# A change to a kernel

A Trainium2 kernel in raw Bass. Each change is traced through the code before it is run; then its result is given, and at the end why.

## The inputs

From the reference program:

~~~python
D_MODEL = 1024
BATCH = 1
SEQ = 256
DEPTH = 2
HEAD_DIM = 64
MIX_WIDTH = D_MODEL
DIFF_WIDTH = MIX_WIDTH // 2
DIFF_HEADS = DIFF_WIDTH // (2 * HEAD_DIM)
SWA_WIDTH = MIX_WIDTH - DIFF_WIDTH
SWA_Q_HEADS = SWA_WIDTH // HEAD_DIM
SWA_KV_HEADS = 2
SWA_GROUP = SWA_Q_HEADS // SWA_KV_HEADS
WINDOW = 128
BLOCK = 128
D_FF = ((8 * D_MODEL // 3 + 127) // 128) * 128
ROPE_THETA = 10000.0
ALPHA = (2.0 * DEPTH) ** 0.25
BETA = (8.0 * DEPTH) ** -0.25
LN_EPS = 1e-5
RMS_EPS = 1e-5
DQ = DIFF_HEADS * 2 * HEAD_DIM
DK = DIFF_HEADS * 2 * HEAD_DIM
DV = DIFF_HEADS * 2 * HEAD_DIM
SQ = SWA_Q_HEADS * HEAD_DIM
SK = SWA_KV_HEADS * HEAD_DIM
SV = SWA_KV_HEADS * HEAD_DIM
IN_COLS = DQ + DK + DV + SQ + SK + SV
CHUNK = 64
D_A = D_MODEL // 2
S5_H = 16
S5_G = D_A // S5_H
S5_P = 64
DT_MIN = 1e-3
DT_MAX = 1e-1
D_B = D_MODEL - D_A
POOL_WINDOWS = (2, 4, 8, 16)
POOL_GROUPS = len(POOL_WINDOWS)
POOL_C = D_B // POOL_GROUPS
SB_HEADS = 16
SB_HEAD_DIM = D_MODEL // SB_HEADS
TOP_K = 2
def setup_inputs(seed=0):
    out = dict(first_inputs(seed))
    for name, value in second_inputs(seed + 1).items():
        if name != "x":
            out[name + "_2"] = value
    return out
def setup_inputs(seed=0):
    import zlib
    import numpy as np
    out = dict(_drawn_inputs(seed))
    spreads = {}
    factors = {'swa_sink': 8.0,
     's5_lambda_re_2': 8.0,
     's5_b_im_2': 2.894,
     's5_c_re_2': 2.69,
     's5_c_im_2': 3.368,
     'ln_ffn_g_2': 3.963}
    for name, (base, spread) in spreads.items():
        noise = np.random.default_rng([zlib.crc32(name.encode()), seed]).standard_normal(out[name].shape)
        drawn = base * np.exp(spread * noise) if base else spread * noise
        out[name] = jnp.asarray(drawn.astype(out[name].dtype))
    for name, factor in factors.items():
        out[name] = (out[name] * factor).astype(out[name].dtype)
    return out
~~~

## The kernel

This version passes the check below. Parts that the changes do not touch are left out, as marked.

~~~python
import math
from contextlib import ExitStack, contextmanager
import numpy as np
import concourse.bass as bass
from concourse import mybir
ALU = mybir.AluOpType
ACT = mybir.ActivationFunctionType
F32 = mybir.dt.float32
F32R = mybir.dt.float32r
I32 = mybir.dt.int32
AX_X = mybir.AxisListType.X
P = 128
T = 256
TT = T // P
D = 1024
KD = D // P
DEPTH = 2
# ... lines 18 to 20 left out
UNIT = 2048
RAW = 6
ALPHA = (2.0 * DEPTH) ** 0.25
LN_EPS = 1e-5
RMS_EPS = 1e-5
HD = 64
# ... lines 27 to 31 left out
N_EXPERTS = 16
# ... lines 33 to 40 left out
STICK_UNITS = 16
PLE_UNITS = 5
# ... lines 43 to 49 stand in the diff
STREAM_AT = 16512
PLE = 256
G5, P5, H5 = 32, 64, 16
S5_TILES = G5 * P5 // P
CHUNK = 4
# ... lines 55 to 57 left out
SLOTS = 64
# ... lines 59 to 68 left out
WORK_AT = 171968
IDENT_AT = 155776
MASKS_AT = 157664
CAUSAL_AT = 160736
# ... lines 73 to 78 stand in the diff
        self.engine, self.n, self.term = engine, {}, {}
    def __call__(self, sem, k=1):
        self.n[id(sem)] = self.n.get(id(sem), 0) + k
        return self.n[id(sem)] + self.term.get(id(sem), 0)
    def ahead(self, sem, k):
        return self.n.get(id(sem), 0) + k + self.term.get(id(sem), 0)
    @contextmanager
    def loop(self, rounds, per_round):
        start = {id(s): self.n.get(id(s), 0) for s, _ in per_round}
        before = dict(self.n)
        with self.engine.Fori(0, rounds) as i:
            self.term = {id(s): i * k for s, k in per_round}
            yield i
        for s, k in per_round:
            assert self.n.get(id(s), 0) - start[id(s)] == k, (s, k, self.n.get(id(s), 0) - start[id(s)])
            self.n[id(s)] = start[id(s)] + rounds * k
        for key, n in self.n.items():
            assert key in start or n == before.get(key), "a semaphore waited for, but not named"
        self.term = {}
def program(nc, a, out):
    with ExitStack() as ctx:
# ... lines 100 to 103 left out
        def sem(name):
            return ctx.enter_context(nc.semaphore(name))
# ... lines 106 to 131 left out
        before = sb("before", [P, N_EXPERTS, N_EXPERTS])
        half_pi = sb("half_pi", [P, 1])
        position = sb("position", [P, TT], I32)
        work = nc.alloc_sbuf_tensor_at("work", [P, 14336], F32, offset=WORK_AT)
        slot_mem = nc.alloc_sbuf_tensor_at("slot_mem", [P, 13600], F32R, offset=WORK_AT)
        lo = [nc.alloc_sbuf_tensor_at(f"w_lo{i}", [P, UNIT], F32R, offset=STREAM_AT + 4 * UNIT * i) for i in range(RAW)]
        late = [nc.alloc_sbuf_tensor_at(f"late{i}", [P, UNIT], F32, offset=STREAM_AT + 4 * UNIT * (RAW + i))
# ... lines 139 to 144 stand in the diff
        ident = ident_r[:, :].bitcast(F32)
        swa_far = nc.alloc_sbuf_tensor_at("swa_far", [P, TT, T], F32R, offset=MASKS_AT + 8 * TT * HD)
        causal_far = nc.alloc_sbuf_tensor_at("causal_far", [P, P + 2], F32R, offset=CAUSAL_AT)
        y_pair, h_pair = ([ctx.enter_context(nc.psum_tensor(name, [P, TT, 512], F32)) for name in names]
                          for names in (("y0", "y1"), ("hh",)))
        y_bank = [[y_pair[c][:, t, :] for c in range(2)] for t in range(TT)]
        h_bank = [h_pair[0][:, t, :] for t in range(TT)]
        score = [h_pair[0], y_pair[1]]
        turn_pair = ctx.enter_context(nc.psum_tensor("turn", [P, TT, 512], F32))
        turn_bank = [turn_pair[:, t, :] for t in range(TT)]
        unit_loaded = [sem(f"unit_loaded{i}") for i in range(RAW)]
# ... lines 156 to 178 left out
        tile_taken = sem("tile_taken")
        dve_link = sem("dve_link")
# ... lines 181 to 207 left out
        fresh_ready = sem("fresh_ready")
        taken_ready = sem("taken_ready")
        w_ready = sem("w_ready")
# ... lines 211 to 247 left out
        overflow_known = sem("overflow_known")
        moe_first = [sem(f"moe_first{s}") for s in range(MOE_RING)]
# ... lines 250 to 255 stand in the diff
        gathered = [sem(f"gathered{l}") for l in range(DEPTH)]
        xe_ready = [sem(f"xe_ready{l}") for l in range(DEPTH)]
        gate_done = [sem(f"gate_done{l}") for l in range(DEPTH)]
        up_done = [sem(f"up_done{l}") for l in range(DEPTH)]
        silu_ready = [sem(f"silu_ready{l}") for l in range(DEPTH)]
        weighted_ready = [sem(f"weighted_ready{l}") for l in range(DEPTH)]
        weighted_turned = [sem(f"weighted_turned{l}") for l in range(DEPTH)]
        spread_ready = [sem(f"spread_ready{l}") for l in range(DEPTH)]
        ye_high = [sem(f"ye_high{l}") for l in range(DEPTH)]
        he_ready = [sem(f"he_ready{l}") for l in range(DEPTH)]
        he_turned = [sem(f"he_turned{l}") for l in range(DEPTH)]
        turned_ready = [sem(f"turned_ready{l}") for l in range(DEPTH)]
        down_done = [sem(f"down_done{l}") for l in range(DEPTH)]
        x_turned_again = [sem(f"x_turned_again{l}") for l in range(DEPTH)]
        xt_again = [sem(f"xt_again{l}") for l in range(DEPTH)]
        ye_ready = [sem(f"ye_ready{l}") for l in range(DEPTH)]
# ... lines 272 to 290 left out
        def wait_used(engine, l, p, i):
            engine.wait_ge(moe_used[l], EXPERT_UNITS * p + i + 1)
        @block.sync
        def _(sp):
            def units(at):
                return a["units"][bass.ds(at, 1)].rearrange("o p c -> (o p) c")
            def load_split(q, row):
                sp.dma_start(raw[q % RAW][:, :], a["units"][row]).then_inc(unit_loaded[q % RAW], 32)
# ... lines 299 to 303 left out
            with sp.Fori(0, rounds) as i:
                for s in range(RAW):
                    sp.wait_ge(unit_used, i * RAW + s + 1)
# ... lines 307 to 353 left out
        def carve(tensor, at, *dims):
            n = int(np.prod(dims))
            v = tensor[:, at:at + n]
            if len(dims) == 1:
                return v
            names = "abcd"[:len(dims)]
            return v.rearrange(f"p ({' '.join(names)}) -> p {' '.join(names)}",
                               **{k: d for k, d in zip(names[1:], dims[1:])})
# ... lines 362 to 379 left out
        after = carve(work, 8192 + 8 * ROW, 2, ROW)
# ... lines 381 to 423 left out
        ple_gate = carve(work, 0, TT, D)
# ... lines 425 to 429 left out
        r_rank = carve(work, 13736, TT, N_EXPERTS)
        r_sum = carve(work, 13768, TT)
        r_gt = carve(work, 5120, TT, N_EXPERTS, N_EXPERTS)
        r_eq = carve(work, 5632, TT, N_EXPERTS, N_EXPERTS)
        tri = carve(slot_mem, 13312, 2, P)
        chosen = carve(slot_mem, 13568, TT, N_EXPERTS)
        tri_ones = swa_mask[:, 0, :]
# ... lines 437 to 450 stand in the diff
        silu_all = carve(work, 4096, TT, D_EXPERT)
        he_all = carve(work, 5120, TT, D_EXPERT)
# ... lines 453 to 458 left out
        def _(pool):
# ... lines 460 to 463 left out
            def load(dst, src, to=const_loaded):
                pool.dma_start(dst, src, allow_slow_non_contiguous=True).then_inc(to, 16)
# ... lines 466 to 472 left out
            pool.memset(before[:, :, :], 1.0).then_inc(pool_link, 1)
            pool.wait_ge(pool_link, seen(pool_link))
            pool.affine_select(out=before[:, :, :], in_=before[:, :, :], compare_op=ALU.is_gt, fill=0.0, base=0,
                               pattern=[[1, N_EXPERTS], [-1, N_EXPERTS]], channel_multiplier=0).then_inc(before_made, 1)
# ... lines 477 to 507 left out
            for l in range(DEPTH):
# ... lines 509 to 525 left out
                    load(pool_mat, a["window_matrices"], pool_loaded)
                ln_rstd()
                if l < DEPTH - 1:
# ... lines 529 to 534 stand in the diff
            link(pool.memset(tri_ones, 1.0))
            link(pool.affine_select(out=tri_ones[:, 0:P], in_=tri_ones[:, 0:P], compare_op=ALU.is_ge, fill=0.0,
                                    base=0, pattern=[[1, P]], channel_multiplier=-1))
            pool.affine_select(out=tri_ones[:, 0:P], in_=tri_ones[:, 0:P], compare_op=ALU.not_equal,
                               fill=-ELSEWHERE, base=0, pattern=[[-1, P]], channel_multiplier=1)\
                .then_inc(const_made, 1)
            pool.wait_ge(st_ready, 4)
# ... lines 542 to 547 stand in the diff
            link(pool.memset(fresh, 0.0))
            for at in (P, ROW - 1):
# ... lines 550 to 555 stand in the diff
            for _ in range(times):
                pe.matmul(dst[:, 0:N_EXPERTS * N_EXPERTS], ident[:, :], before.rearrange("p a b -> p (a b)"), start=True, stop=True)
        def mm3(pe, dst, left, right, start, stop):
            pe.matmul(dst, left[0], right[0], start=start, stop=False)
            pe.matmul(dst, left[0], right[1], start=False, stop=False)
            return pe.matmul(dst, left[1], right[0], start=False, stop=stop)
        @block.tensor
        def _(pe):
# ... lines 564 to 628 left out
            def output(halves, cols):
                w = []
                def part(t, at):
# ... lines 632 to 701 left out
            def gated(ready, beside=None):
# ... lines 703 to 730 left out
                before = unit(2)
# ... lines 732 to 750 left out
            def hybrid(l):
# ... lines 752 to 770 left out
                def turn(i):
# ... lines 772 to 777 left out
                    for c in range(1 if i < 8 else 2):
                        src = p1[:, i % 2] if i < 8 else e1[:, i % 2, c]
# ... lines 780 to 783 left out
                def pv(i):
# ... lines 785 to 793 left out
                    for c in range(1 if i < 8 else 2):
                        if i < 8:
                            cols = slice((i // 2) * P, (i // 2 + 1) * P)
                            dst = y_bank[t][0][:, cols]
                        else:
                            head = 2 * ((i - 8) // 2) + c
                            dst = y_bank[t][0][:, head * HD:(head + 1) * HD]
# ... lines 801 to 832 left out
                part = output((0, 1), (1, 0))
# ... lines 834 to 851 left out
            def stick_breaking():
# ... lines 853 to 897 left out
                part = output((0, 1), (0, 1))
# ... lines 899 to 919 left out
            def s5_and_pool():
                first_tile([y_bank[t][0] for t in range(TT)])
                w_u = [unit(4) for _ in range(2)]
                def features(m):
                    if m >= 2:
                        pe.wait_ge(u_ready, m - 1)
                    dst = y_bank[m % 2][1][:, (m // 2) * T:(m // 2 + 1) * T]
# ... lines 927 to 966 left out
                def outputs(c):
                    if c >= 2:
                        pe.wait_ge(y_read, c - 1)
                    dst = turn_bank[c % 2]
# ... lines 971 to 1022 left out
                    w.append(unit(4))
                    four(y_bank[0][c][:, :], w[c], 0, 0, meanwhile=second_half if c == 0 else None, first=False, last=True,
                         meanwhile_at=2).then_inc(y_half, 1)
# ... lines 1026 to 1039 stand in the diff
                    for k in range(KD):
                        mm = mm3(pe, h_bank[0][0:N_EXPERTS, 0:T], (rw_hi[:, k, :], rw_lo[:, k, :]),
                                 (xt_hi[:, k, :], xt_lo[:, k, :]), k == 0, k == KD - 1)
# ... lines 1043 to 1068 left out
                for at, left, t, start, stop in products:
                    mm = pe.matmul(h_bank[0][:, at * N_EXPERTS:(at + 1) * N_EXPERTS], left, chosen[:, t], start=start,
# ... lines 1071 to 1073 left out
                for t in range(TT):
                    mm = four(y_bank[t][1][:, :], last, 1, t)
# ... lines 1076 to 1088 stand in the diff
                after, seen.n = seen.n, dict(before)
                with pe.Else():
                    whole_experts(l)
                for s in moe_first + moe_loaded:
                    assert seen.n.get(id(s)) == after.get(id(s))
            def moe_pair(l, s, first):
                loaded = (moe_first if first else moe_loaded)[s]
# ... lines 1096 to 1098 left out
                return [v.rearrange("p (k c) -> p k c", k=4) for v in halves(moe_slot(l, s, first))]
            def gathered_experts(l):
# ... lines 1101 to 1112 stand in the diff
                        if u == 0:
                            mm.then_inc(moe_used[l], 1)
                    mm.then_inc(done, 1)
                def turn_weighted(p):
                    pe.wait_ge(weighted_ready[l], seen(weighted_ready[l]))
                    for t in range(TT):
                        mm = pe.transpose(side_bank[:, t * P:(t + 1) * P], weighted[:, p, t, :], ident[:, :])
                        mm.then_inc((moe_used, weighted_turned)[t][l], 1)
                def turn_pair_of(release):
                    pe.wait_ge(he_ready[l], seen(he_ready[l]))
                    for k in range(4):
                        mm = pe.transpose(gate_bank[:, k * P:(k + 1) * P], he[:, k * P:(k + 1) * P], ident[:, :])
                        if release and k == 0:
                            mm.then_inc(moe_used[l], 1)
                    mm.then_inc(he_turned[l], 1)
                def down_pair(first, next_):
                    pe.wait_ge(turned_ready[l], seen(turned_ready[l]))
                    pe.wait_ge(spread_ready[l], seen(spread_ready[l]))
                    for c, dst in enumerate((up_bank, side_bank)):
                        w = moe_pair(l, 4 + c, first)
                        for k in range(4):
                            for b in range(2):
                                mm = pe.matmul(dst[half(b), :], turned[:, k, half(b)], w[b][:, k, :], start=k == 0, stop=k == 3)
                                if c == 1 and k == 0 and b == 0:
                                    mm.then_inc(moe_used[l], 1)
# ... lines 1138 to 1149 stand in the diff
                        for part in (ye_hi, ye_lo):
# ... lines 1151 to 1187 stand in the diff
                    keep_busy(pe, h_bank[0], 7)
            def whole_experts(l):
                banks = [(h_bank[0], turn_bank[1]), (h_bank[1], turn_bank[0])]
                def weights(e, s, begun):
                    return (moe_half if e % 2 else moe_pair)(l, s, not begun)[e % 2]
                def expert(e, begun=True, last=False):
                    odd, first = e % 2 == 1, e == 0 and not begun
                    for g in range(2):
                        for u in range(2):
                            w = weights(e, 2 * g + u, begun)
                            for t in range(TT):
                                for k in range(4):
                                    mm = pe.matmul(banks[g][t][:, :], xt_all[:, 4 * u + k, t * P:(t + 1) * P], w[:, k, :],
                                                   start=u == 0 and k == 0, stop=u == 1 and k == 3)
                                    if u == 0 and t == 0 and k == 0 and ((g == 0 and not odd and not first) or (g == 1 and odd)):
                                        mm.then_inc(moe_used[l], 1)
                            if u == 0 and odd:
                                mm.then_inc(moe_used[l], 1)
                        mm.then_inc((gate_done, up_done)[g][l], 1)
                    pe.wait_ge(he_ready[l], seen(he_ready[l]))
                    for t in range(TT):
                        for k in range(4):
                            mm = pe.transpose(h_bank[k // 2][:, k % 2 * T + t * P:k % 2 * T + (t + 1) * P],
                                              he_all[:, t, k * P:(k + 1) * P], ident[:, :])
                            if odd and t == 0 and k == 0:
                                mm.then_inc(moe_used[l], 1)
                    mm.then_inc(he_turned[l], 1)
                    pe.wait_ge(turned_ready[l], seen(turned_ready[l]))
                    if first:
                        pe.wait_ge(tile_taken, seen(tile_taken, TT))
                    w = [weights(e, 4 + c, begun) for c in range(2)]
                    for t in range(TT):
                        for c in range(2):
                            for k in range(4):
                                mm = pe.matmul(y_bank[t][c][:, :], turned_all[:, k, t * P:(t + 1) * P],
                                               w[c][:, k, :], start=first and k == 0, stop=last and k == 3)
                                if odd and t == 1 and c == 1 and k == 0:
                                    mm.then_inc(moe_used[l], 1)
# ... lines 1226 to 1231 stand in the diff
                                          x[:, t, k * P:(k + 1) * P], ident[:, :])
                mm.then_inc(x_turned_again[l], 1)
# ... lines 1234 to 1236 left out
                with seen.loop(N_EXPERTS // 2 - 2, [(s, 32) for s in moe_loaded] + [(he_ready[l], 2), (turned_ready[l], 2)]):
# ... lines 1238 to 1241 left out
                pe.wait_ge(down_done[l], N_EXPERTS)
                pe.transpose(turn_bank[0][:, 0:P], ident[:, :], ident[:, :]).then_inc(moe_used[l], 1)
                pe.transpose(turn_bank[0][:, 0:P], ident[:, :], ident[:, :]).then_inc(moe_out, 1)
# ... lines 1245 to 1260 left out
        def _(act):
# ... lines 1262 to 1267 left out
            def split(times=1):
                for _ in range(times):
                    r = n[0] % RAW
                    act.wait_ge(unit_loaded[r], seen(unit_loaded[r], 32))
                    act.activation(hi[r][:, :], raw[r][:, :], ACT.Copy).then_inc(hi_ready, 1)
# ... lines 1273 to 1280 left out
            def gated(aside=(), beside=None):
# ... lines 1282 to 1309 left out
                for j in range(1, (FF_PEELED if beside is None else FF_STEPS - 2) + 1):
                    ahead = peeled_splits(j)
# ... lines 1312 to 1407 left out
            def stick_breaking():
# ... lines 1409 to 1429 left out
                for j in range(6):
                    split_to(2 * j + 4)
                    if 1 <= j <= 4:
                        dst = (qt2, kt2)[(j - 1) // 2]
# ... lines 1434 to 1489 left out
            def s5_and_pool():
# ... lines 1491 to 1496 left out
                def features(m):
                    act.wait_ge(u_done, m + 1)
                    src = y_bank[m % 2][1][:, (m // 2) * T:(m // 2 + 1) * T].rearrange("p (n j) -> p j n", j=CHUNK)
# ... lines 1500 to 1510 left out
                for b in range(2):
                    act.activation(pooled_t[:, 2 * b:2 * b + 2, :], y_bank[b][0][:, :].rearrange("p (g t) -> p g t", g=2),
                                   ACT.Copy).then_inc(pooled_ready, 1)
# ... lines 1514 to 1526 left out
                def high(c):
                    act.wait_ge(s5_dve, seen(s5_dve))
                    act.activation(xt_hi[:, c, :], y5[:, c], ACT.Copy).then_inc(xt_hi_ready, 1)
# ... lines 1530 to 1556 left out
            def before_experts(l):
                high_xt(1)
                split_to(4)
# ... lines 1560 to 1565 stand in the diff
                        act.activation(ple_gate[:, t, j * 512:(j + 1) * 512], y_bank[t][j][:, :], ACT.Sigmoid)\
                            .then_inc(ple_sig, 1)
                act.preload_act_table(ACT.Silu)
# ... lines 1569 to 1580 stand in the diff
                before, first = dict(seen.n), n[0]
                with act.If(act.value_load(overflow[0:1, 0:1], min_val=0, max_val=1) == 0):
                    gathered_experts(l)
                seen.n, n[0] = dict(before), first
                with act.Else():
                    whole_experts(l)
                if l < DEPTH - 1:
                    wait_used(act, l, PAIRS - 1, EXPERT_UNITS - 1)
                    split()
            def split_freed(l):
                wait_used(act, l, PAIRS - 1, 3)
# ... lines 1592 to 1618 stand in the diff
                    ins = act.activation(xt_all[:, 2 * g:2 * g + 2, :], src[:, :].rearrange("p (k t) -> p k t", k=2), ACT.Copy)
                ins.then_inc(xt_again[l], 1)
                with seen.loop(N_EXPERTS, [(gate_done[l], 1), (he_turned[l], 1)]):
                    act.wait_ge(gate_done[l], seen(gate_done[l]))
                    for t, src in enumerate((h_bank[0], turn_bank[1])):
                        ins = act.activation(silu_all[:, t], src[:, :], ACT.Silu)
                    ins.then_inc(silu_ready[l], 1)
                    act.wait_ge(he_turned[l], seen(he_turned[l]))
# ... lines 1627 to 1629 left out
                    ins.then_inc(turned_ready[l], 1)
# ... lines 1631 to 1653 left out
        def _(dve):
# ... lines 1655 to 1685 left out
            def gated(k, aside=(), looped=True):
# ... lines 1687 to 1702 left out
                for j in range(1, (FF_PEELED if looped else FF_STEPS - 2) + 1):
                    ahead = peeled_splits(j)
# ... lines 1705 to 1815 left out
            def hybrid(l):
# ... lines 1817 to 1835 left out
                def maxima(i):
# ... lines 1837 to 1841 left out
                    else:
                        two = slice(2 * ((i - 8) // 2), 2 * ((i - 8) // 2) + 2)
# ... lines 1844 to 2045 left out
            def s5_and_pool():
# ... lines 2047 to 2118 left out
                def part(c, n_):
# ... lines 2120 to 2128 left out
                for b in range(2):
                    two = slice(2 * b, 2 * b + 2)
# ... lines 2131 to 2141 left out
            def before_experts(l):
# ... lines 2143 to 2151 left out
                dve.tensor_tensor(r_sel, turned_s, bias, ALU.add).then_inc(dve_link, 1)
# ... lines 2153 to 2165 left out
                def rank(values, n_values, dst):
                    shape = [P, TT, n_values, n_values]
                    mine = values.rearrange("p t (e o) -> p t e o", o=1).broadcast_to(shape)
# ... lines 2169 to 2171 left out
                    dve.tensor_tensor(g, others, mine, ALU.is_gt).then_inc(dve_link, 1)
                    dve.tensor_tensor(q, others, mine, ALU.is_equal).then_inc(dve_link, 1)
# ... lines 2174 to 2187 left out
                share = r_sum.rearrange("p (t o) -> p t o", o=1).broadcast_to([P, TT, N_EXPERTS])
# ... lines 2189 to 2191 left out
                dve.tensor_scalar(slot_of, h_bank[0][:, 0:TT * N_EXPERTS].rearrange("p (t e) -> p t e", t=TT), ELSEWHERE,
                                  None, ALU.add).then_inc(dve_link, 1)
# ... lines 2194 to 2200 stand in the diff
                for t in range(TT):
                    if t == 0:
# ... lines 2203 to 2210 left out
                    ins.then_inc(tile_taken, 1)
                    dve.wait_ge(tile_taken, seen(tile_taken))
                base[0] += PLE_UNITS
            def experts(l):
                dve.wait_ge(overflow_known, l + 1)
                before, first = dict(seen.n), n[0]
# ... lines 2217 to 2221 left out
            def add_half(t, c):
                v = x[:, t, c * 512:(c + 1) * 512]
                dve.tensor_tensor(v, v, y_bank[t][c][:, :], ALU.add).then_inc(dve_link, 1)
# ... lines 2225 to 2227 left out
            def variance(t):
                dve.wait_ge(dve_link, seen(dve_link, 0))
                link(dve.bn_aggr(moments[:, t, :], stats[:, t].rearrange("p c s -> p (c s)")))
                dve.tensor_scalar(moments[:, t, 1:2], moments[:, t, 1:2], LN_EPS, None, ALU.add).then_inc(var_ready, 1)
                dve.wait_ge(var_ready, seen(var_ready))
            def apply_norm(t, done):
                link(dve.scalar_tensor_tensor(out=x[:, t, :], in0=x[:, t, :], scalar=moments[:, t, 0:1],
                                              in1=ln_gb[:, 0, :], op0=ALU.subtract, op1=ALU.mult))
                dve.wait_ge(rstd_ready, seen(rstd_ready))
                for c in range(2):
                    v = x[:, t, c * 512:(c + 1) * 512]
                    dve.scalar_tensor_tensor(out=v, in0=v, scalar=rstd[:, t, 0:1], in1=ln_gb[:, 1, c * 512:(c + 1) * 512],
                                             op0=ALU.mult, op1=ALU.add).then_inc(done, 1)
            def next_input():
# ... lines 2242 to 2257 stand in the diff
                for b in range(2):
                    for t in range(TT):
                        ins = dve.tensor_scalar(weighted[:, p, t, b * SLOTS:(b + 1) * SLOTS], slot_row,
# ... lines 2261 to 2276 stand in the diff
                    dve.scalar_tensor_tensor(out=he, in0=h_bank[1][:, :], scalar=gate_of[:, p], in1=silu, op0=ALU.mult,
                                             op1=ALU.mult).then_inc(he_ready[l], 1)
                    for c, src in enumerate((h_bank[1], turn_bank[1])):
                        dve.wait_ge(ye_high[l], seen(ye_high[l]))
                        dve.tensor_tensor(ye_lo[:, c, :], src[:, :], ye_hi[:, c, :].bitcast(F32), ALU.subtract)\
                            .then_inc(ye_ready[l], 1)
                        if not next_ and c == 0:
# ... lines 2284 to 2297 stand in the diff
                    add_half(0, 1)
                    variance(0)
# ... lines 2300 to 2306 left out
                else:
# ... lines 2308 to 2313 left out
                    add_half(1, 1)
                    variance(1)
# ... lines 2316 to 2321 stand in the diff
                    dve.wait_ge(silu_ready[l], seen(silu_ready[l]))
                    dve.wait_ge(up_done[l], seen(up_done[l]))
                    for t, up in enumerate((h_bank[1], turn_bank[0])):
                        ins = dve.scalar_tensor_tensor(out=he_all[:, t], in0=up[:, :], scalar=column(gates, t, e),
                                                       in1=silu_all[:, t], op0=ALU.mult, op1=ALU.mult)
                    ins.then_inc(he_ready[l], 1)
                dve.wait_ge(x_mixed, seen(x_mixed, TT))
# ... lines 2329 to 2372 left out
def packed_units(a):
# ... lines 2374 to 2376 left out
    def pair(v, w, u, c0, w0):
        both = [m[512 * u:512 * u + 512, c:c + HALF].reshape(4, P, HALF) for m, c in ((v, c0), (w, w0))]
        return np.concatenate(both, axis=2).transpose(1, 0, 2).reshape(P, UNIT)
# ... lines 2380 to 2454 left out
~~~

## The check

Each version is built for the chip and then run in the instruction-level simulator with its race detector on. The run must end, and the outputs must be finite and agree with the reference within bounds. A version can fail by a data race, a semaphore race, a deadlock, NaN or inf, wrong values, a read of memory that it has not written, or a refusal by the build. The simulator fills memory that was never written with NaN and refuses most reads of bytes that still belong to an earlier tile.

## Change 1, to the kernel above

~~~diff
--- before.py
+++ after.py
@@ -43,7 +43,7 @@
 EXPERT_UNITS = 6
 MOE_RING = EXPERT_UNITS
 PAIRS = N_EXPERTS // 2
-PAIR_ROUNDS = (PAIRS - 4) // 2
+GATHERING = PAIRS - 2
 BEFORE_MOE = [2 * DEPTH * FF_UNITS + DEPTH * HYBRID_UNITS + S5_UNITS + PLE_UNITS]
 BEFORE_MOE.append(BEFORE_MOE[0] + STICK_UNITS + PLE_UNITS)
 N_UNITS = BEFORE_MOE[-1]
@@ -73,6 +73,8 @@
 SPARE_AT = WORK_AT + 4 * 8704
 XT_LO_AT = STREAM_AT + 4 * (2 * RAW * UNIT + TT * D + KD * T)
 HT_AT = XT_LO_AT + 4 * (KD * T + 2 * TT * HALF)
+GATE_AT = XT_LO_AT + 4 * KD * T
+X_AT = STREAM_AT + 4 * 2 * RAW * UNIT
 C_FREQ, C_TIME, C_PAR, C_END = 0, 32, 288, 290
 class Tally:
     def __init__(self, engine):
@@ -139,6 +141,8 @@
                 for i in range(RAW)]
         pooled_t = nc.alloc_sbuf_tensor_at("pooled_t", [P, 4, T], F32, offset=XT_LO_AT)
         pool_rows = nc.alloc_sbuf_tensor_at("pool_rows", [P, TT, 512], F32, offset=HT_AT)
+        x_low = nc.alloc_sbuf_tensor_at("x_low", [P, TT, D], F32R, offset=X_AT)
+        ye_mem = nc.alloc_sbuf_tensor_at("ye_mem", [P, 2048], F32R, offset=GATE_AT)
         overflow = sb("overflow", [P, 1], I32)
         late_far = sb("late_far", [P, P + 2], F32R)
         ident_r = nc.alloc_sbuf_tensor_at("ident_r", [P, P], F32R, offset=IDENT_AT)
@@ -250,6 +254,9 @@
         moe_loaded = [sem(f"moe_loaded{s}") for s in range(MOE_RING)]
         moe_used = [sem(f"moe_used{l}") for l in range(DEPTH)]
         x_mixed = sem("x_mixed")
+        x_high_ready = sem("x_high_ready")
+        x_low_ready = sem("x_low_ready")
+        x_whole = [sem(f"x_whole{l}") for l in range(DEPTH)]
         moe_out = sem("moe_out")
         moe_part = [sem(f"moe_part{l}") for l in range(DEPTH)]
         slots_ready = [sem(f"slots_ready{l}") for l in range(DEPTH)]
@@ -437,14 +444,15 @@
         slot_of = carve(small, 64, TT, N_EXPERTS)
         most = carve(small, 98, 1)
         slot_row = time_row[:, 0:SLOTS]
-        xe = carve(work, 2048, 2, KD, 2 * SLOTS)
-        pick = carve(work, 4096, 2, TT, 2 * SLOTS)
+        xe = [carve(work, at, KD, 4 * SLOTS) for at in (2048, 8704)]
+        pick = carve(slot_mem, 4096, TT, 4 * SLOTS)
         weighted = carve(work, 4608, 2, TT, 2 * SLOTS)
         silu = carve(work, 5120, D_EXPERT)
         he = carve(work, 5632, D_EXPERT)
         turned = carve(work, 6144, 4, 2 * SLOTS)
-        ye_hi = carve(slot_mem, 6656, 2, 512)
-        ye_lo = carve(slot_mem, 7680, 2, 512)
+        x_high = carve(slot_mem, 6656, TT, D)
+        ye_hi = carve(ye_mem, 0, 2, 512)
+        ye_lo = carve(ye_mem, 1024, 2, 512)
         spread = carve(slot_mem, 12800, 2, T)
         gate_of = carve(small, 100, 2, 1)
         xt_all = carve(work, 2048, KD, T)
@@ -529,6 +537,9 @@
                     next_ln(a["ln_g"][l + 1, 0], a["ln_b"][l + 1, 0])
                 else:
                     next_ln(a["ln_mix_g_2"][0], a["ln_mix_b_2"][0])
+            def low_x(l):
+                pool.wait_ge(x_high_ready, l + 1)
+                pool.tensor_tensor(x_low[:, :, :], x[:, :, :], x_high.bitcast(F32), ALU.subtract).then_inc(x_low_ready, 1)
             def load_p(l):
                 load(h[:, :, :], a["p_2"][l, 0].rearrange("(t p) c -> p t c", p=P), p_loaded)
             pool.wait_ge(pooled, 1)
@@ -542,6 +553,7 @@
             load_p(0)
             ln_rstd()
             next_ln(a["ln_ffn_g_2"][0], a["ln_ffn_b_2"][0])
+            low_x(0)
             ln_rstd()
             next_ln(a["ln_mix_g_2"][1], a["ln_mix_b_2"][1])
             load_p(1)
@@ -550,6 +562,7 @@
                 pool.memset(fresh[:, :, at:at + 1], 1.0).then_inc(fresh_ready, 1)
             ln_rstd()
             next_ln(a["ln_ffn_g_2"][1], a["ln_ffn_b_2"][1])
+            low_x(1)
             ln_rstd()
             pool.wait_ge(gb_loaded, 2 * 16 * 10)
         def keep_busy(pe, dst, times):
@@ -1026,14 +1039,14 @@
                 four(y_bank[1][0][:, :], w[0], 0, 1, first=False, last=True).then_inc(unit_used, 1)
                 turn_x(0)
                 four(y_bank[1][1][:, :], w[1], 0, 1, first=False, last=True).then_inc(unit_used, 1)
-            def gather(l, p, half, dst, release=False):
-                for k in range(4):
-                    for t in range(TT):
-                        at = 4 * half + k
-                        mm = pe.matmul(dst[:, k * P:(k + 1) * P], x[:, t, at * P:(at + 1) * P], pick[:, p, t, :],
-                                       start=t == 0, stop=t == TT - 1)
-                        if release and k == 0 and t == 0:
-                            mm.then_inc(moe_used[l], 1)
+            def gather(l, r, dst, release=False):
+                for k in range(2 * r, 2 * r + 2):
+                    for part in (x_high, x_low):
+                        for t in range(TT):
+                            mm = pe.matmul(dst[:, (k % 2) * 4 * SLOTS:(k % 2 + 1) * 4 * SLOTS], part[:, t, k * P:(k + 1) * P],
+                                           pick[:, t, :], start=part is x_high and t == 0, stop=part is x_low and t == TT - 1)
+                            if release and k % 2 == 0 and part is x_high and t == 0:
+                                mm.then_inc(moe_used[l], 1)
                 mm.then_inc(gathered[l], 1)
             def before_experts(l):
                 def route():
@@ -1076,13 +1089,17 @@
                 mm.then_inc(unit_used, 1)
                 turn_h(p=True)
                 pe.wait_ge(slots_ready[l], seen(slots_ready[l]))
-                gather(l, 0, 0, turn_bank[1])
-                gather(l, 0, 1, h_bank[1])
+                pe.wait_ge(x_low_ready, l + 1)
+                gather(l, 0, turn_bank[1])
+                gather(l, 1, h_bank[1])
+                gather(l, 2, h_bank[0])
+                pe.wait_ge(xe_ready[l], seen.ahead(xe_ready[l], 1))
+                gather(l, 3, turn_bank[1])
                 pe.wait_ge(ple_sig, seen(ple_sig, 2 * TT))
                 down(True, True)
             def experts(l):
                 pe.wait_ge(overflow_known, l + 1)
-                pe.wait_ge(xe_ready[l], seen(xe_ready[l], 2))
+                pe.wait_ge(xe_ready[l], seen(xe_ready[l], 4))
                 before = dict(seen.n)
                 with pe.If(pe.value_load(overflow[0:1, 0:1], min_val=0, max_val=1) == 0):
                     gathered_experts(l)
@@ -1101,12 +1118,13 @@
                 gate_bank, up_bank, xe_bank, side_bank = h_bank[0], h_bank[1], turn_bank[0], turn_bank[1]
                 def half(b):
                     return slice(SLOTS * b, SLOTS * b + SLOTS)
-                def project(p, i, dst, done, release=False, first=False):
+                def project(n_, i, dst, done, release=False, first=False):
+                    mine = xe[n_ // 2 % 2]
                     for u in range(2):
                         w = moe_pair(l, i + u, first)
                         for k in range(4):
                             for b in range(2):
-                                mm = pe.matmul(dst[half(b), :], xe[:, p, 4 * u + k, half(b)], w[b][:, k, :],
+                                mm = pe.matmul(dst[half(b), :], mine[:, 4 * u + k, half(2 * (n_ % 2) + b)], w[b][:, k, :],
                                                start=u == 0 and k == 0, stop=u == 1 and k == 3)
                                 if release and u == 0 and k == 0 and b == 0:
                                     mm.then_inc(moe_used[l], 1)
@@ -1138,12 +1156,11 @@
                             if not next_ and c == 1 and k == 1:
                                 scatter_last(0)
                         mm.then_inc(down_done[l], 1)
-                def scatter(p, first):
-                    for c in range(2):
-                        for t in range(TT):
-                            for part in (ye_hi, ye_lo):
-                                pe.matmul(y_bank[t][c][:, :], spread[:, p, t * P:(t + 1) * P], part[:, c, :],
-                                          start=first and part is ye_hi, stop=False)
+                def scatter(p, first, c):
+                    for t in range(TT):
+                        for part in (ye_hi, ye_lo):
+                            pe.matmul(y_bank[t][c][:, :], spread[:, p, t * P:(t + 1) * P], part[:, c, :],
+                                      start=first and part is ye_hi, stop=False)
                 def scatter_last(c):
                     pe.wait_ge(ye_ready[l], seen(ye_ready[l]))
                     for t in range(TT):
@@ -1151,37 +1168,34 @@
                             mm = pe.matmul(y_bank[t][c][:, :], spread[:, 1, t * P:(t + 1) * P], part[:, c, :], start=False,
                                            stop=part is ye_lo)
                         mm.then_inc(moe_out if c == 1 and t == 1 else moe_part[l], 1)
-                def pair(p, before=True, first=False, next_=True):
-                    if before:
+                def pair(n_):
+                    p, before, next_, gathering = n_ % 2, n_ > 0, n_ < PAIRS - 1, n_ < GATHERING
+                    if before and n_ <= GATHERING:
                         pe.wait_ge(xe_ready[l], seen(xe_ready[l], 2))
-                    project(p, 0, gate_bank, gate_done[l], release=before, first=not before)
+                    project(n_, 0, gate_bank, gate_done[l], release=before, first=not before)
                     if before:
                         pe.wait_ge(ye_ready[l], seen(ye_ready[l], 2))
                     turn_weighted(p)
-                    project(p, 2, up_bank, up_done[l], first=not before)
-                    if next_:
-                        pe.wait_ge(slots_ready[l], seen(slots_ready[l]))
-                        gather(l, 1 - p, 0, xe_bank, release=True)
+                    project(n_, 2, up_bank, up_done[l], first=not before)
+                    if gathering:
+                        if p == 0:
+                            pe.wait_ge(slots_ready[l], seen(slots_ready[l]))
+                        gather(l, 2 * p, xe_bank, release=True)
+                    if n_ == 1:
+                        pe.wait_ge(tile_taken, seen(tile_taken, TT))
+                    if before:
+                        scatter(1 - p, n_ == 1, 0)
                     if not next_:
-                        scatter(1 - p, False)
-                    turn_pair_of(not next_)
-                    if first:
-                        pe.wait_ge(tile_taken, seen(tile_taken, TT))
+                        scatter(1 - p, False, 1)
+                    turn_pair_of(not gathering)
                     if before and next_:
-                        scatter(1 - p, first)
-                    if next_:
+                        scatter(1 - p, n_ == 1, 1)
+                    if gathering:
                         pe.wait_ge(xe_ready[l], seen.ahead(xe_ready[l], 1))
-                        gather(l, 1 - p, 1, xe_bank)
+                        gather(l, 2 * p + 1, xe_bank)
                     down_pair(not before, next_)
-                pair(0, before=False)
-                pair(1, first=True)
-                with seen.loop(PAIR_ROUNDS, [(s, 64) for s in moe_loaded] + [
-                        (slots_ready[l], 2), (xe_ready[l], 4), (he_ready[l], 2), (turned_ready[l], 2), (ye_ready[l], 4),
-                        (weighted_ready[l], 2), (spread_ready[l], 2)]):
-                    for p in range(2):
-                        pair(p)
-                pair(0)
-                pair(1, next_=False)
+                for n_ in range(PAIRS):
+                    pair(n_)
                 scatter_last(1)
                 pe.transpose(turn_bank[0][:, 0:P], ident[:, :], ident[:, :]).then_inc(moe_used[l], 1)
                 if l < DEPTH - 1:
@@ -1226,6 +1240,7 @@
                             if t == 0 and last:
                                 mm.then_inc(moe_part[l], 1)
                     mm.then_inc(down_done[l], 1)
+                pe.wait_ge(x_whole[l], 1)
                 for t in range(TT):
                     for k in range(KD):
                         mm = pe.transpose((h_bank + turn_bank)[k // 2][:, k % 2 * T + t * P:k % 2 * T + (t + 1) * P],
@@ -1560,6 +1575,7 @@
                 act.wait_ge(routed, l + 1)
                 act.activation(score_t, h_bank[0][0:N_EXPERTS, 0:T], ACT.Sigmoid).then_inc(route_sig, 1)
                 split_to(PLE_UNITS)
+                act.activation(x_high[:, :, :], x[:, :, :], ACT.Copy).then_inc(x_high_ready, 1)
                 for j in range(2):
                     wait_units(2 * j + 2)
                     for t in range(TT):
@@ -1569,12 +1585,12 @@
                 act.wait_ge(h_turned, seen(h_turned))
                 act.activation(ht_hi[:, :, :].rearrange("p k t -> p (k t)"), turn_bank[0][:, :], ACT.Copy)\
                     .then_inc(ht_hi_ready, 1)
-                copy_xe(l, 0, 0, turn_bank[1])
-                copy_xe(l, 0, 1, h_bank[1])
+                for r, src in enumerate((turn_bank[1], h_bank[1], h_bank[0], turn_bank[1])):
+                    copy_xe(l, 0, r, src)
                 stage_done(PLE_UNITS)
-            def copy_xe(l, p, half, src):
+            def copy_xe(l, two, r, src):
                 act.wait_ge(gathered[l], seen(gathered[l]))
-                act.activation(xe[:, p, 4 * half:4 * half + 4, :], src[:, :].rearrange("p (k c) -> p k c", k=4), ACT.Copy)\
+                act.activation(xe[two % 2][:, 2 * r:2 * r + 2, :], src[:, :].rearrange("p (k c) -> p k c", k=2), ACT.Copy)\
                     .then_inc(xe_ready[l], 1)
             def experts(l):
                 act.wait_ge(overflow_known, l + 1)
@@ -1592,27 +1608,23 @@
                 for _ in range(2):
                     split()
             def gathered_experts(l):
-                def pair(p, next_=True):
+                def pair(n_):
+                    p, next_, gathering = n_ % 2, n_ < PAIRS - 1, n_ < GATHERING
                     act.wait_ge(gate_done[l], seen(gate_done[l]))
                     act.activation(silu, h_bank[0][:, :], ACT.Silu).then_inc(silu_ready[l], 1)
-                    if next_:
-                        copy_xe(l, 1 - p, 0, turn_bank[0])
+                    if gathering:
+                        copy_xe(l, n_ // 2 + 1, 2 * p, turn_bank[0])
                     act.wait_ge(he_turned[l], seen(he_turned[l]))
                     act.activation(turned.rearrange("p k s -> p (k s)"), h_bank[0][:, :], ACT.Copy).then_inc(turned_ready[l], 1)
-                    if next_:
-                        copy_xe(l, 1 - p, 1, turn_bank[0])
+                    if gathering:
+                        copy_xe(l, n_ // 2 + 1, 2 * p + 1, turn_bank[0])
                     for c, src in enumerate((h_bank[1], turn_bank[1])):
                         act.wait_ge(down_done[l], seen(down_done[l]))
                         act.activation(ye_hi[:, c, :], src[:, :], ACT.Copy).then_inc(ye_high[l], 1)
                     if not next_ and l < DEPTH - 1:
                         split_freed(l)
-                for p in range(2):
-                    pair(p)
-                with seen.loop(PAIR_ROUNDS, [(gate_done[l], 2), (gathered[l], 4), (he_turned[l], 2), (down_done[l], 4)]):
-                    for p in range(2):
-                        pair(p)
-                pair(0)
-                pair(1, next_=False)
+                for n_ in range(PAIRS):
+                    pair(n_)
             def whole_experts(l):
                 act.wait_ge(x_turned_again[l], 1)
                 for g, src in enumerate(h_bank + turn_bank):
@@ -2194,7 +2206,7 @@
                 link(dve.tensor_reduce(most, h_bank[0][:, TT * N_EXPERTS:(TT + 1) * N_EXPERTS], AX_X, ALU.max))
                 dve.wait_ge(dve_link, seen(dve_link))
                 dve.tensor_scalar(overflow[:, :], most, SLOTS + 0.5, None, ALU.is_gt).then_inc(overflow_known, 1)
-                pick_slots(l, 0, 0)
+                pick_slots(l, 0)
                 weigh(l, 0, 0)
                 split_to(PLE_UNITS)
                 low_h()
@@ -2242,16 +2254,24 @@
                 split()
                 low_xt(0)
                 split()
+            def mix_parts():
+                for t in range(TT):
+                    dve.scalar_tensor_tensor(out=x[:, t, :], in0=x_low[:, t, :].bitcast(F32), scalar=ALPHA, in1=ple_gate[:, t, :],
+                                             op0=ALU.mult, op1=ALU.add).then_inc(dve_link, 1)
+                dve.wait_ge(dve_link, seen(dve_link, TT))
+                for t in range(TT):
+                    dve.scalar_tensor_tensor(out=x[:, t, :], in0=x_high[:, t, :].bitcast(F32), scalar=ALPHA, in1=x[:, t, :],
+                                             op0=ALU.mult, op1=ALU.add).then_inc(x_mixed, 1)
             def mix_input():
                 for t in range(TT):
                     dve.scalar_tensor_tensor(out=x[:, t, :], in0=x[:, t, :], scalar=ALPHA, in1=ple_gate[:, t, :],
                                              op0=ALU.mult, op1=ALU.add).then_inc(x_mixed, 1)
             def column(table, t, e):
                 return table[:, t, e:e + 1] if isinstance(e, int) else table[:, t, bass.ds(e, 1)]
-            def pick_slots(l, e, p):
-                for b in range(2):
+            def pick_slots(l, e):
+                for b in range(4):
                     for t in range(TT):
-                        ins = dve.tensor_scalar(pick[:, p, t, b * SLOTS:(b + 1) * SLOTS], slot_row,
+                        ins = dve.tensor_scalar(pick[:, t, b * SLOTS:(b + 1) * SLOTS], slot_row,
                                                 column(slot_of, t, e + b), None, ALU.is_equal)
                 ins.then_inc(slots_ready[l], 1)
             def weigh(l, e, p):
@@ -2261,16 +2281,18 @@
                                                 column(slot_of, t, e + b), column(gates, t, e + b), ALU.is_equal, ALU.mult)
                 ins.then_inc(weighted_ready[l], 1)
             def gathered_experts(l):
-                def pair(e, p, next_=True):
-                    if next_:
-                        pick_slots(l, e + 2, 1 - p)
+                def pair(n_):
+                    e, p, next_ = 2 * n_, n_ % 2, n_ < PAIRS - 1
+                    if n_ < GATHERING and p == 0:
+                        dve.wait_ge(gathered[l], 2 * n_ + 4)
+                        pick_slots(l, e + 4)
                     dve.wait_ge(weighted_turned[l], seen(weighted_turned[l]))
                     dve.tensor_scalar(spread[:, p, :], turn_bank[1][:, 0:T], 0.0, None, ALU.is_gt)
                     dve.tensor_reduce(gate_of[:, p], turn_bank[1][:, 0:T], AX_X, ALU.add).then_inc(spread_ready[l], 1)
                     if next_:
                         weigh(l, e + 2, 1 - p)
                     else:
-                        mix_input()
+                        mix_parts()
                     dve.wait_ge(spread_ready[l], seen(spread_ready[l]))
                     dve.wait_ge(silu_ready[l], seen(silu_ready[l]))
                     dve.wait_ge(up_done[l], seen(up_done[l]))
@@ -2284,14 +2306,8 @@
                             dve.wait_ge(x_mixed, seen(x_mixed, TT))
                             dve.wait_ge(moe_part[l], 1)
                             add_half(0, 0)
-                for p in range(2):
-                    pair(2 * p, p)
-                with seen.loop(PAIR_ROUNDS, [(weighted_turned[l], 2), (spread_ready[l], 2), (silu_ready[l], 2),
-                                             (up_done[l], 2), (ye_high[l], 4)]) as i:
-                    for p in range(2):
-                        pair(4 * i + (4 + 2 * p), p)
-                pair(N_EXPERTS - 4, 0)
-                pair(N_EXPERTS - 2, 1, next_=False)
+                for n_ in range(PAIRS):
+                    pair(n_)
                 dve.wait_ge(gb_loaded, 32 * (8 + 2 * l))
                 if l < DEPTH - 1:
                     dve.wait_ge(moe_part[l], 3)
@@ -2316,6 +2332,8 @@
                     for t in range(TT):
                         apply_norm(t, x_final)
             def whole_experts(l):
+                dve.wait_ge(gathered[l], 4)
+                dve.tensor_tensor(x[:, :, :], x_low[:, :, :].bitcast(F32), x_high.bitcast(F32), ALU.add).then_inc(x_whole[l], 1)
                 dve.wait_ge(x_turned_again[l], 1)
                 mix_input()
                 with seen.loop(N_EXPERTS, [(silu_ready[l], 1), (up_done[l], 1)]) as e:
~~~

### Trace

1. The hunks in order.
   - Constants: `PAIR_ROUNDS` goes, `GATHERING` = 6 comes. `GATE_AT` and `X_AT` are new.
   - Tensors: `x_low` at `X_AT`, `ye_mem` at `GATE_AT`.
   - Semaphores: `x_high_ready`, `x_low_ready`, `x_whole`.
   - Carves: two `xe` buffers of 2048 words, `pick` for four experts, `x_high` at 6656, `ye_hi`/`ye_lo` moved to `ye_mem`.
   - Pool: `low_x` called twice.
   - PE: `gather` takes rounds of two k with high and low parts; four gathers before the experts; `xe_ready` counts 4; `project`, `scatter` and `pair` are rewritten and unrolled; the whole branch waits for `x_whole`.
   - ACT: writes `x_high`, copies four rounds, its pairs are unrolled.
   - DVE: `pick_slots` covers four experts; `mix_parts` replaces `mix_input` in the gathered branch; the pairs are unrolled; the whole branch restores x.

2. Addresses. `X_AT` = 16512 + 98304 = 114816, and `x_low` ends at 123008. `XT_LO_AT` = 16512 + 114688 = 131200. The formula reserves TT*D words at `X_AT`, and the name, `x_whole` and the restore show that `x_low` lies on x. The line allocating x is left out. `GATE_AT` = 139392, so `ye_mem` ends at 147584, before `IDENT_AT` 155776. No growth in space there.

3. Work words: `xe[0]` 2048–4096, `pick` 4096–4608, `weighted` 4608–5120, `silu` to 5632, `he` to 6144, `turned` to 6656, `x_high` to 8704, `xe[1]` to 10752, `spread` from 12800. No overlap among live tables. `SPARE_AT` is word 8704, but its user is left out.

4. Does the in-place subtraction destroy x too early? ACT reads x into `x_high` after `routed`, when the x transposes for routing are done. Pool waits for `x_high_ready`, l + 1, then writes `x_low`. Elementwise, same bytes, same partitions. PE waits for `x_low_ready`, l + 1, before gathering. Closed. GpSimd touches only SBUF here.

5. PSUM in the first gathers. Each bank takes two k of 256 columns. The second k's start clears the bank's bits, but the first k's group is finished, so its data stay. Rounds use turn 1, h 1, h 0, turn 1; the fourth waits for `xe_ready` at 0 + 1, the copy of the first. DVE has read `h_bank[0]` for `slot_of` and `most` before `slots_ready`. ACT copies in the same order, giving `xe_ready` = 4.

6. Counts through the pairs.
   - n = 0: PE has seen 4; the second gather waits for 5; ACT's first copy gives 5, its second 6.
   - n = 1: waits for 6, gathers rounds 2 and 3, then `xe_ready` is 8.
   - n = 2: waits for 8 and reads `xe[1]`.
   - n = 6: waits for 4 + 12 = 16, the total; n = 7 needs nothing new.
   
   DVE waits for `gathered` 4, 8 and 12 at n = 0, 2, 4 before rewriting `pick`; these are exactly the gathers using the old table. The new tables cover experts 4–7, 8–11, 12–15. Nothing hangs there.

7. Can ACT overwrite an `xe` buffer still read? At n = 2 it writes `xe[0]` after that pair's gather, which PE issues after pairs 0 and 1. Matmuls complete in program order, so it is safe. `xe_bank` is reused only after the previous copies were counted.

8. `moe_used`: project release, the `u == 0` increment of each of the two projects, weighted transpose, one of gather/`turn_pair_of`, and one in `down_pair`. For n = 6 and 7 `turn_pair_of(not gathering)` takes over the gather's increment. Round 2 has k = 4 even, so `k % 2 == 0` gives one increment. Balanced.

9. `scatter` reads `ye` and `spread[1 - p]` of the previous pair. PE waited for both `ye_ready`; ACT refills `ye_hi` only after this pair's `down_done`, behind both scatters. DVE rewrites that spread after the next `weighted_turned`, also behind them. `ye_lo` over the feed-forward hidden area follows PE's `down(True, True)`; pool's `load_p(1)` stands after the norm that consumes y. The left-out waits of `next_ln` cannot be checked.

10. `mix_parts` at n = 7. All gathers precede the `weighted_turned` DVE waits on, so overwriting x is ordered. The second pair of instructions reads the first's x after `dve.wait_ge(dve_link, seen(dve_link, TT))`. Inside the branch this is sound. The gathered branch now raises `dve_link` by TT = 2 more than before. Does the other branch do so?

11. The whole branch gets a `tensor_tensor` that increments `x_whole[l]`, then `mix_input()`, which increments only `x_mixed`. No addition to `dve_link`. Both branches must leave one tally, since layer 1's code is built once: ACT shows `seen.n, n[0] = dict(before), first` before `Else` and carries on with the whole branch's tally. DVE saves the same `before, first`; its If/Else lines are left out, but five lines stand there, the size of the same form, with no changed line. In the passing version the totals had to agree: a higher tally than count would hang, a lower one would leave waits short.

12. Effect in a run without overflow. After layer 0 the semaphore is W + 2 while the tally says W. The next DVE instruction with `then_inc(dve_link, 1)` makes W + 3; its wait asks for W + 1, already met. From there every `dve_link` wait is met two increments early, so a consumer is not held for its producer. An example in layer 1 is `r_sel` feeding the ranking, and `link(dve.bn_aggr(...))` feeding the addition. The Trainium skill's Vector engine page says the drain does not make a same-engine read after write safe without a semaphore. These are unordered write/read pairs.

13. Could it hang or be a semaphore race instead? The count is too high, so no wait starves. The increments come from one in-order engine, so what is lost is ordering of the data. If layer 0 overflowed, the whole branch would run and the fault would hide; 256 tokens with two choices over 16 experts average 32 against 64 slots, so the gathered path is likelier.

14. The whole branch itself: DVE waits for `gathered` 4, restores x, PE waits for `x_whole`, and `mix_input` waits for PE's transposes. Ordered.

15. Weighing: the pair pipeline, banks and new buffers close. The one fault found is the two uncounted `dve_link` increments at the join, resting on the unseen DVE If/Else having ACT's form. The forecast is a data race between dependent DVE instructions after layer 0's experts.

Verdict before the run: it fails with a data race (chance of passing: 30 in 100).

### Result

The version failed with a data race.

~~~text
RaceCondition: Single-core race (core 0)
READ(work_49) without proper synchronization with prior op WRITE(work_49) which is DVE instruction #1102, but this READ is only synchronized with DVE instructions through #1097.
Prior Instruction I-12229 : DVE TensorScalarPtr wait:S[fresh_ready]>=2 out=[dt.float32@work_49_set+12051:[[14336, 128], [-1, 772]]] in=[dt.float32@work_49_set+8963:[[14336, 128], [-1, 772]], 1, dt.float32@work_49_set+12823:[[14336, 128], [-1, 772]]] op0=AluOpType.mult reverse0=False op1=AluOpType.add reverse1=False apply_transpose=False is_tensor_scalar_addr=False is_scalar_tensor_tensor=True is_tensor_tensor_scan=True negate_second_output=False  update:S[dve_link]++1
Current Instruction I-12232 : DVE TensorTensor wait:S[taken_ready]>=1 out=[dt.float32@work_49_set+9736:[[14336, 128], [386, 2], [1, 385]]] in=[dt.float32@work_49_set+9736:[[14336, 128], [386, 2], [1, 385]], dt.float32@work_49_set+11281:[[14336, 128], [386, 2], [1, 385]]] op=AluOpType.mult  update:S[w_ready]++1
~~~

## Trying a fix

Steps 10 to 12 found this: the TT uncounted `dve_link` increments of `mix_parts`. DVE TensorTensor I-12232 reads `work_49` from 11281 while scan I-12229, DVE #1102, is unordered; its wait reaches #1097. The repair orders `mix_parts` on the per-layer `x_whole[l]`, outside the joined tally.

~~~diff
--- before.py
+++ after.py
@@ -2255,9 +2255,9 @@
                 low_xt(0)
                 split()
-            def mix_parts():
+            def mix_parts(l):
                 for t in range(TT):
                     dve.scalar_tensor_tensor(out=x[:, t, :], in0=x_low[:, t, :].bitcast(F32), scalar=ALPHA, in1=ple_gate[:, t, :],
-                                             op0=ALU.mult, op1=ALU.add).then_inc(dve_link, 1)
-                dve.wait_ge(dve_link, seen(dve_link, TT))
+                                             op0=ALU.mult, op1=ALU.add).then_inc(x_whole[l], 1)
+                dve.wait_ge(x_whole[l], TT)
                 for t in range(TT):
                     dve.scalar_tensor_tensor(out=x[:, t, :], in0=x_high[:, t, :].bitcast(F32), scalar=ALPHA, in1=x[:, t, :],
@@ -2293,5 +2293,5 @@
                         weigh(l, e + 2, 1 - p)
                     else:
-                        mix_parts()
+                        mix_parts(l)
                     dve.wait_ge(spread_ready[l], seen(spread_ready[l]))
                     dve.wait_ge(silu_ready[l], seen(silu_ready[l]))
~~~

The gathered branch no longer adds to `dve_link` beyond what the whole branch adds, so later waits match again. `x_whole[l]` starts at zero in each layer, and only the whole branch has another waiter on it, so its count of TT cannot clash. The risk is a second fault in layer 1, whose experts come after the reported race, or wrong values from the split x. Chance of passing: 84 in 100.

The patched version passed the check.

The run confirms that keeping `dve_link` out of `mix_parts` cures the fault; the patched version was not run on a chip. The same order holds inside the branch, and nothing is given up. That the tally leaves by the whole branch rests on DVE's left-out If/Else. Whether any run took the whole branch is not shown.

## Why change 1 failed

Code after the join is built once with one tally, so both branches must raise each shared running semaphore equally. Before the change they did so for `dve_link`, and each later wait held its consumer until its producer had finished.

The deciding rule, that same-engine order does not make a read after write safe, comes from the Trainium skill's Vector engine page, and the race detector applies it in the message. That page measured stale tails on trn2, and the reader starts at the scan's last-written end, so a chip may be harmed too (not run). The same page says one intervening DVE instruction removes the effect, and whether one stands between the two is not printed.

The trace in hindsight. The forecast was right. Step 12 decided it, from step 10's "raises `dve_link` by TT = 2 more than before" and step 11's join.

The addresses in step 2, the word ranges in step 3, the `xe_ready` counts 5, 6, 8 and 16 in step 6, and the `gathered` waits 4, 8 and 12 recount as stated.

Step 11 rested on DVE's left-out If/Else lines; the failure and the pass of the patched version support its reading. Step 12's examples come from layer 1's experts and norm, while the reported pair is a scan and a multiply, likely earlier in that layer. Step 9's "feed-forward hidden area" is a guess at unprinted lines. Step 13's choice of the gathered path fits the result.

To carry over. When an instruction counted on a shared running semaphore is added inside one branch of a runtime If/Else, check that the other branch adds the same number of increments, because code after the join waits on one tally for both.
